# A change to a kernel

A Trainium2 kernel in Tile. Each change is traced through the code before it is run; then its result is given, and at the end why.

## The inputs

From the reference program:

~~~python
D_MODEL = 1024
BATCH = 1
SEQ = 512
DEPTH = 2
DEC_BATCH = 8
DEC_SEQ = 4
PAST_LEN = 2048
PAGE_SIZE = 128
N_META = 16
N_A_LAYERS = DEPTH // 2
N_B_LAYERS = DEPTH - N_A_LAYERS
RW_HEAD = 64
RW_HEADS = D_MODEL // RW_HEAD
RW_DECAY_LORA = 64
RW_A_LORA = 64
RW_GATE_LORA = 128
GN_EPS = 64e-5
MLA_HEADS = D_MODEL // 128
QK_NOPE = 128
QK_ROPE = 64
V_HEAD = 128
KV_RANK = D_MODEL // 4
Q_RANK = 3 * D_MODEL // 8
ROPE_BASE = 10000.0
Q_BLOCK = 128
ATTN_SCALE = (QK_NOPE + QK_ROPE) ** -0.5
D_FF = 4 * D_MODEL
NORM_EPS = 1e-6
kernel_name = 'rwkv7_mla_yoco_decode_step'
~~~

The reference program's inputs, by name, type and shape:

~~~text
x_prompt: float32 [1, 512, 1024]
x_sample: float32 [8, 4, 1024]
state_wkv: float32 [1, 8, 16, 64, 64]
state_shift: float32 [1, 8, 1024]
cache_latent: float32 [160, 128, 256]
cache_krope: float32 [160, 128, 64]
page_table: int32 [8, 16]
meta_tokens: float32 [16, 1024]
rw_mu: float32 [1, 6, 1024]
rw_wr: float32 [1, 1024, 1024]
rw_wk: float32 [1, 1024, 1024]
rw_wv: float32 [1, 1024, 1024]
rw_wo: float32 [1, 1024, 1024]
rw_w0: float32 [1, 1024]
rw_w1: float32 [1, 1024, 64]
rw_w2: float32 [1, 64, 1024]
rw_a0: float32 [1, 1024]
rw_a1: float32 [1, 1024, 64]
rw_a2: float32 [1, 64, 1024]
rw_g1: float32 [1, 1024, 128]
rw_g2: float32 [1, 128, 1024]
rw_kk: float32 [1, 1024]
rw_ka: float32 [1, 1024]
rw_rk: float32 [1, 16, 64]
rw_lnx_g: float32 [1, 1024]
rw_lnx_b: float32 [1, 1024]
norm_mix: float32 [2, 1024]
norm_ffn: float32 [2, 1024]
ffn_up: float32 [2, 1024, 4096]
ffn_down: float32 [2, 4096, 1024]
kv_norm: float32 [1024]
w_dkv: float32 [1024, 256]
lat_norm: float32 [256]
w_kr: float32 [1024, 64]
w_uk: float32 [256, 8, 128]
w_uv: float32 [256, 8, 128]
w_dq: float32 [1, 1024, 384]
q_norm: float32 [1, 384]
w_uq: float32 [1, 384, 8, 192]
w_o_mla: float32 [1, 1024, 1024]
norm_final: float32 [1024]
~~~

## The kernel

This version passes the check below. Parts that the changes do not touch are left out, as marked.

~~~python
import math
from contextlib import ExitStack, contextmanager
import numpy as np
import concourse.bass as bass
import concourse.tile as tile
from concourse import mybir
F32 = mybir.dt.float32
F32R = mybir.dt.float32r
I32 = mybir.dt.int32
BF16 = mybir.dt.bfloat16
AF = mybir.ActivationFunctionType
ALU = mybir.AluOpType
AX = mybir.AxisListType
PSUM = bass.MemoryType.PSUM
DRAM = bass.MemoryType.DRAM
D = 1024
KT = 8
NMETA = 16
SEQ = 512
TP = SEQ + NMETA
DB = 8
DT = 4
TS = DB * DT
T = TP + TS
TH = T // 2
TA = 256
TPAD = 576
NCH = 9
C = 64
H = 16
NP = 8
NPAGE = 16
PAGE = 128
PAST = NPAGE * PAGE
NH = 8
RANK = 256
QR = 384
ROPE = 64
N1 = TP - NMETA + TS
N1H = N1 // 2
ATTN_SCALE = 192 ** -0.5
DECAY_C = math.exp(-0.5)
NORM_EPS = 1e-6
GN_EPS = 64e-5
VECS = ["mu0", "mu1", "mu2", "mu3", "mu4", "mu5", "w0", "a0", "kk", "ka", "rk", "lng", "lnb",
        "mix0", "mix1", "ffn0", "ffn1", "kvn", "fin"]
VI = {n: i for i, n in enumerate(VECS)}
def _fm(v):
    return np.ascontiguousarray(v.reshape(-1, 128).T)
def _wchunks(w, width=128):
    k, m = w.shape
    return w.reshape(k // 128, 128, m // width, width).transpose(2, 1, 0, 3).reshape(m // width, 128, -1)
# ... lines 53 to 66 left out
    same = (seq[:, None] == seq[None, :]) & (s[:, None] < 48) & (s[None, :] < 48)
# ... lines 68 to 78 left out
def _consts_mla():
# ... lines 80 to 82 left out
    pos = np.concatenate([np.arange(TP), np.tile(PAST + np.arange(DT), DB)]).astype(np.float32)
    ang = (pos[:, None] * inv[None, :]).astype(np.float32).astype(np.float64)
    c["cos"] = np.tile(np.cos(ang).T.astype(np.float32), (4, 1))
    c["sin"] = np.tile(np.sin(ang).T.astype(np.float32), (4, 1))
# ... lines 87 to 93 left out
def _masks_mla():
    q = np.arange(128)
    causal = np.where(q[None, :] <= q[:, None], 0.0, -1e30)
    own = np.zeros((2, 128, 32))
    for g in range(2):
        for r in range(128):
            b, t = 4 * g + r // 32, r % 4
            for k in range(32):
                own[g, r, k] = 0.0 if (k // 4 == b and k % 4 <= t) else -1e30
    m = np.concatenate([np.eye(128), causal, own[0], own[1]], 1)
    return m.astype(mybir.dt.np(BF16))
CONSTS = _consts()
COFF = {}
# ... lines 107 to 110 left out
CW = _o
def lay_out(a):
# ... lines 113 to 118 left out
    vec = [a["rw_mu"][0][m] for m in range(6)] + [a["rw_w0"][0], a["rw_a0"][0], a["rw_kk"][0], a["rw_ka"][0],
           a["rw_rk"][0].reshape(-1), a["rw_lnx_g"][0], a["rw_lnx_b"][0], a["norm_mix"][0], a["norm_mix"][1],
           a["norm_ffn"][0], a["norm_ffn"][1], a["kv_norm"], a["norm_final"]]
# ... lines 122 to 132 left out
    ch += f0
    pad = lambda c: np.concatenate([c, np.zeros(c.shape[:2] + (1024 - c.shape[2],), f)], 2)
    ch.append(_wchunks(a["w_dq"][0]))
    ch.append(_wchunks(a["w_dkv"]))
# ... lines 137 to 149 left out
    r["lorag"] = np.ascontiguousarray(_wchunks(a["rw_g2"][0]))
    st = a["state_wkv"][0].reshape(DB, NP, 2, 64, 64)
    r["state"] = np.ascontiguousarray(st.transpose(2, 4, 1, 0, 3)).reshape(128, NP, DB, 64)
    r["qng"] = _fm(a["q_norm"][0])
    r["latg"] = _fm(a["lat_norm"])
# ... lines 155 to 158 left out
    cl, ck = a["cache_latent"], a["cache_krope"]
    npg = cl.shape[0]
    lt = cl.reshape(npg, 64, 2, 2, 128).transpose(0, 4, 3, 2, 1).reshape(npg, 128, 256)
    kt = ck.reshape(npg, 64, 2, 64).transpose(0, 2, 3, 1).reshape(npg, 128, 64)
# ... lines 163 to 165 left out
    r["pt"] = np.ascontiguousarray(pt.reshape(1, -1))
    r["ptr"] = np.ascontiguousarray(np.repeat(pt.reshape(DB * NPAGE // 2, 2), 64, axis=1).T)
    r["g128"] = np.arange(128).astype(np.int32).reshape(128, 1)
    r["g64"] = (np.arange(128) % 64).astype(np.int32).reshape(128, 1)
    return r
OUT_SHAPES = {
    "o_shift": (128, KT, 9),
    "o_wkvp": (128, NP, 64),
    "o_wkvs": (128, NP, DB, 64),
    "o_lat": (128, 2, T),
    "o_kr": (64, T),
    "o_y": (128, KT, N1),
}
class Kern:
    NA, NB, NS, NM, NC = 21, 10, 9, 36, 22
    EARLY = 2
    wide = TPAD
    ORDER = ["B0 P C0 P D-1 A1 P E0 P"] * NP
    def __init__(self, tc, I, O):
        self.tc, self.nc, self.I, self.O = tc, tc.nc, I, O
        self.es = ExitStack()
        P = lambda **k: self.es.enter_context(tc.tile_pool(**k))
        self.cp = P(name="cp", bufs=1)
        self.wp = P(name="wp", bufs=2)
        self.ps = P(name="ps", bufs=2, space=PSUM)
        self.dr = P(name="dr", bufs=1, space=DRAM)
        self.xp = P(name="xp", bufs=1)
        self.wq, self.wi, self.pumps = [], 0, []
        r8 = lambda i: list(range(i, i + 8))
        up, dn = [r8(32), r8(40), r8(56), r8(72)], [r8(48), r8(64), r8(80), r8(88)]
        e = self.EARLY
        early = sum((up[q] + dn[q] for q in range(e)), [])
        late = up[e] + sum((up[q] + dn[q - 1] for q in range(e + 1, 4)), []) + dn[3]
        wo1 = list(range(28, 32))
        self.wseq = list(range(28)) + wo1 + early + wo1 + early + late
        self.wseq += range(96, I["wall"].shape[0])
        self.nw = len(self.wseq)
        self.npage = I["latT"].shape[0]
    def a(self, name, shape=None, dt=F32):
        return self.ap_.tile(shape or [128, self.wide], dt, tag="a", name=name)
    def b(self, name, shape):
        return self.bq_.tile(shape, F32, tag="b", name=name, bufs=self.nb)
    def s(self, name):
        return self.ap_.tile([128, 2, 64], F32, tag="s", name=name, bufs=self.NS)
    def ring(self, tag, name, shape, bufs, pool=None):
        return (pool or self.rp).tile(shape, F32, tag=tag, name=name, bufs=bufs)
    def f2(self, name, shape, dt=F32R):
        t = self.bq_.tile([shape[0], 2] + shape[1:], dt, tag="b", name=name, bufs=self.nb)
        return t[:, 0], t[:, 1]
    def q(self, st, name, shape):
        return self.a(name, shape) if st else self.ring("r", name, shape, NP)
    def xr(self, name, shape=None):
        return self.ring("x", name, shape or [128, TPAD], 2 * KT)
    def pt(self, p, name, shape=None):
        return self.a(name, shape)
    def keep(self, name, shape=None):
        return self.xp.tile(shape or [128, T], F32, tag="keep", name=name, bufs=KT)
    def c(self, name, shape=None, dt=F32):
        if self.cp_ is None:
            return self.a(name, shape, dt)
        return self.cp_.tile(shape or [128, self.wide], dt, tag="c", name=name)
    def pool(self, name, bufs=1, side=None):
        e = ExitStack()
        return e.enter_context(self.tc.tile_pool(name=name, bufs=bufs, side=side, reuse_waits="tile")), e
    def mm(self, n=TH):
        t = self.ps.tile([128, 1024], F32, tag="mm", name="mm", bufs=2)
        return t.rearrange("p (h n) -> p h n", n=512)[:, :, :n]
    def sm(self):
        return self.ps.tile([128, 512], F32, tag="sm", name="sm", bufs=4)
    def prefetch(self, keep=None):
        if self.wi >= self.nw:
            return
        nc, i = self.nc, self.wi
        self.wi += 1
        raw = self.wp.tile([128, 1024], F32, tag="raw", name=f"raw{i}", bufs=2)
        nc.sync.dma_start(raw, self.I["wall"][self.wseq[i]])
        tile = keep or (lambda n: self.wp.tile([128, 1024], F32R, tag=n, name=f"{n}{i}"))
        hi, lo = tile("whi"), tile("wlo")
        nc.scalar.copy(hi, raw)
        nc.vector.tensor_sub(lo, raw, hi.bitcast(F32))
        self.wq.append((hi, lo))
    def next_w(self, width=128, used=1024):
        while not self.wq:
            self.prefetch()
        hi, lo = self.wq.pop(0)
        self.prefetch()
        return tuple(t[:, :used].rearrange("p (k m) -> p k m", m=width) for t in (hi, lo))
    def mm3(self, v, w, xs, off, n, first=True, last=True):
        nc = self.nc
        wh, wl = w
        for k, (xh, xl) in enumerate(xs):
            for e, (wt, xt) in enumerate(((wh, xh), (wh, xl), (wl, xh))):
                for h in range(2):
                    nc.tensor.matmul(v[:, h, :], wt[:, k, :], xt[:, off + h * n: off + (h + 1) * n],
                                     start=(first and k == 0 and e == 0), stop=(last and k == len(xs) - 1 and e == 2))
    def pmul(self, out, a, b):
        self.nc.gpsimd.tensor_mul(out, a, b)
    def mmk(self, v, w, xs):
        wh, wl = w
        for k, (xh, xl) in enumerate(xs):
            for e, (wt, xt) in enumerate(((wh, xh), (wh, xl), (wl, xh))):
                self.nc.tensor.matmul(v, wt[:, k, :], xt, start=(k == 0 and e == 0), stop=(k == len(xs) - 1 and e == 2))
    def mmf(self, v, lhs, rhs, n, start=True, stop=True):
        for h in range(2):
            self.nc.tensor.matmul(v[:, h, :], lhs, rhs[:, h * n:(h + 1) * n], start=start, stop=stop)
    def vec(self, name, k):
        i = VI[name] * KT + k
        return self.vecs[:, i:i + 1]
    def vecall(self, name):
        return self.vecs[:, VI[name] * KT:(VI[name] + 1) * KT]
    def low(self):
        tc = self.tc
        @contextmanager
        def lane():
            old = tc.cur_priority
            tc.cur_priority = self.lane
            yield
            self.lane = tc.cur_priority
            tc.cur_priority = old
        return lane()
    def pump(self, n):
        while n > 0 and self.pumps:
            try:
                next(self.pumps[0])
                n -= 1
            except StopIteration:
                self.pumps.pop(0)
    def split(self, hi, lo, src, gain=None):
        nc = self.nc
        if gain is None:
            nc.scalar.copy(hi, src)
            nc.vector.tensor_sub(lo, src, hi.bitcast(F32))
        else:
            nc.scalar.activation(hi, src, AF.Copy, scale=gain)
            nc.vector.scalar_tensor_tensor(lo, src, gain, hi.bitcast(F32), ALU.mult, ALU.subtract)
    def rsqrt(self, out, psv, scale, bias, power=-0.5):
        nc = self.nc
        nc.scalar.activation(out.rearrange("p (h n) -> p h n", h=2), psv, AF.Ln, scale=scale, bias=bias)
        nc.scalar.activation(out, out, AF.Exp, scale=power)
    def setup(self):
        nc, cp, I = self.nc, self.cp, self.I
        nc.scalar.preload_act_table_set("natural_log_exp_and_others")
        self.vecs = cp.tile([128, len(VECS) * KT], F32, name="vecs")
        self.cst = cp.tile([128, CW], F32, name="cst")
# ... lines 310 to 318 left out
        self.eps = cp.tile([128, 3], F32, name="eps")
# ... lines 320 to 322 left out
        self.neg = cp.tile([128, 3 * KT], F32, name="neg")
# ... lines 324 to 326 left out
    def rwkv(self):
        nc, tc, I, O, dr = self.nc, self.tc, self.I, self.O, self.dr
        cst = self.k
        ident = cst["ident"]
        hv = lambda t: t[:, :T].rearrange("p (h n) -> p h n", n=TH)
        c9 = lambda t: t.rearrange("p (c n) -> p c n", n=64)
        halves = (slice(0, 64), slice(64, 128))
        W_D = dr.tile([NCH, 128, H, 128], F32, name="W_D")
        R_D = dr.tile([NCH, 128, NP, 64], F32, name="R_D")
        AK_D = dr.tile([NCH, 128, H, 64], F32, name="AK_D")
        V_D = dr.tile([NCH, 128, NP, 64], F32, name="V_D")
        VF_D = dr.tile([NP, 128, T], F32, name="VF_D")
        BV_D = dr.tile([NP, 128, T], F32, name="BV_D")
        A_D = dr.tile([2, 2, 4, 8, 64, 64], F32, name="A_D")
        At_D = dr.tile([2, 8, 64, 64], F32, name="At_D")
        X_D = [dr.tile([2, 2, 4, 8, 32, 32], F32, name=f"X_D{i}") for i in range(2)]
        XT_D = [dr.tile([2, 4, 8, 32, 32], F32, name=f"XT_D{i}") for i in range(2)]
        X16_D = dr.tile([3, 2, 8, 16, 16], F32, name="X16_D")
        LE = self.cp.tile([128, NP, 17], F32, name="LE")
# ... lines 346 to 354 left out
        def pair(name, k):
            return tuple(self.rp.tile([128, T], F32R, tag="x", name=f"{name}{i}{k}", bufs=2 * KT) for i in "hl")
        def mix(m, k, a=0, b=T, t=None):
            t = self.a(f"mx{m}_{k}") if t is None else t
            nc.vector.scalar_tensor_tensor(t[:, a:b], xx[k][:, a:b], self.vec(f"mu{m}", k), xn[k][:, a:b], ALU.mult, ALU.add)
            return t
        def mixs(m, k, hl, a=0, b=T, t=None):
            t = mix(m, k, a, b, t)
            self.split(hl[0][:, a:b], hl[1][:, a:b], t[:, a:b])
        xv = [pair("xv", k) for k in range(KT)]
        V = [self.a(f"V{p}") for p in range(NP)]
# ... lines 366 to 378 left out
        held = lambda n: self.bq_.tile([128, 1024], F32R, tag="b", name=n, bufs=self.nb)
# ... lines 380 to 382 left out
        def values(acc, w, k, i):
            xh, xl = xv[k]
            s = spans[i]
            for p in range(4):
                for e, (wt, xt) in enumerate(((w[0], xh), (w[0], xl), (w[1], xh))):
                    nc.tensor.matmul(acc[p][i], wt[:, k % 2, 128 * p:128 * p + 128], xt[:, s], start=(k == 0 and e == 0), stop=(k == KT - 1 and e == 2))
        def accs():
            acc = []
            for p in range(2):
                t = self.ps.tile([128, 1024], F32, tag="mm", name="mm", bufs=2)
                acc.append((t[:, 0:TA], t[:, 512:512 + T - TA]))
            return acc + [(self.sm()[:, :TA], self.sm()[:, :T - TA]) for p in range(2)]
        def leave(acc, half, i):
            for p in range(4):
                (nc.scalar.copy if p % 2 else nc.vector.tensor_copy)(V[4 * half + p][:, spans[i]], acc[p][i])
# ... lines 398 to 447 left out
        nc.scalar.activation(hv(hg), vg, AF.Exp, scale=-1.0)
# ... lines 449 to 470 left out
        xr, xk = [], []
# ... lines 472 to 475 left out
        for p in range(NP):
# ... lines 477 to 484 left out
            xk.append((self.xp.tile([128, T], F32R, tag="keep", name=f"xkh{p}", bufs=KT), self.a(f"xkl{p}", dt=F32R)))
            mixs(2, p, (xk[p][0], xk[p][1][:, :T]), t=self.a(f"mx2{p}"))
        def inverse(st):
            N = [self.q(st, f"N{st}{i}", [128, 16, 32]) for i in range(2)]
            X = self.b(f"X{st}", [128, 32, 32])
            nc.gpsimd.memset(X, 0.0)
            nc.gpsimd.memset(X.rearrange("p a b -> p (a b)")[:, 0:1024:33], 1.0)
            src = A_D[st].rearrange("q r c s t -> (q r c) s t")
            for i in range(2):
                for b in range(2):
                    nc.sync.dma_start(N[i][64 * b:64 * b + 64], src[:, 32 * b + 16 * i:32 * b + 16 * i + 16, 32 * b:32 * b + 32])
            yield
            for j in range(31):
                n = 31 - j
                tmp = self.a("itmp")[:, :(j + 1) * n].rearrange("p (a b) -> p a b", b=n)
                nr = N[j // 16][:, j % 16:j % 16 + 1, j + 1:32]
                nc.vector.tensor_mul(tmp, X[:, 0:j + 1, j:j + 1].to_broadcast([128, j + 1, n]), nr.to_broadcast([128, j + 1, n]))
                nc.vector.tensor_sub(X[:, 0:j + 1, j + 1:32], X[:, 0:j + 1, j + 1:32], tmp)
                yield
            nc.sync.dma_start(X_D[st].rearrange("b q r c s t -> (b q r c) s t"), X)
            XT = self.b(f"XT{st}", [128, 32, 32])[0:64]
            nc.vector.tensor_copy(XT, X[0:64].rearrange("p s t -> p t s"))
            nc.sync.dma_start(XT_D[st].rearrange("q r c s t -> (q r c) s t"), XT)
            yield
        def inverse_tail():
            t = self.a("N16")
            N = t[0:48, 0:256].rearrange("p (a b) -> p a b", b=16)
            t = self.a("X16")
            X = t[0:48, 0:256].rearrange("p (a b) -> p a b", b=16)
# ... lines 514 to 531 left out
        G = [dict() for _ in range(NP)]
        def sigm(rows, lw2, bias, out_bias, t):
            z = self.mm()
            for h in range(2):
                nc.tensor.matmul(z[:, h, :], lw2[rows], hw[rows, h * TH:(h + 1) * TH], start=True, stop=True)
            nc.scalar.activation(hv(t), z, AF.Exp, scale=-1.0, bias=bias)
            nc.gpsimd.memset(t[:, T:], 0.0)
            nc.scalar.activation(t[:, :T], t[:, :T], AF.Ln, bias=1.0)
            nc.scalar.activation(t[:, :T], t[:, :T], AF.Exp, scale=-1.0, bias=out_bias)
            return t
        def stage_a(p):
            g = G[p]
            lw2 = self.ring("lw", f"lw{p}", [128, 128], 2, self.ap_)
            nc.sync.dma_start(lw2, I["lora2"][p])
            lw, L = self.xr("lw"), self.xr("L")
            sigm(halves[0], lw2, self.neg[:, p:p + 1], self.eps[:, 2:3], lw)
            g["av"] = av = sigm(halves[1], lw2, self.neg[:, KT + p:KT + p + 1], 0.0, self.xr("av"))
            nc.vector.tensor_tensor_scan(L, cst["d0"], lw, 0.0, ALU.mult, ALU.add)
            nc.gpsimd.tensor_sub(lw, L, lw)
            g["lam"] = lam = self.xr("lam")
            nc.scalar.activation(lam, L, AF.Exp, scale=-1.0)
            nc.scalar.activation(L, L, AF.Exp)
            nc.scalar.activation(lw, lw, AF.Exp, scale=-1.0)
            g["ilam"], g["lamp"] = L, lw
            nc.gpsimd.tensor_copy(LE[:, p, 0:8], lam[:, 63:512:64])
            nc.gpsimd.tensor_copy(LE[:, p, 8:17], lam[:, TP - 1:T:DT])
            g["fac"] = fac = self.a("fac")
            nc.vector.tensor_scalar(fac, av, self.vec("ka", p), self.neg[:, 2 * KT + p:2 * KT + p + 1], ALU.mult, ALU.add)
        def stage_b(p):
            g = G[p]
            g["s0"] = s0 = self.a(f"s0_{p}", [128, DB, 64])
            nc.sync.dma_start(s0, I["state"][:, p])
            w = self.next_w()
            kv = self.mm()
            self.mm3(kv, w, xk, 0, TH)
            g["kkr"], g["ks"] = kkr, ks = self.xr(f"kkr{p}"), self.xr("ks")
            nc.gpsimd.memset(kkr[:, T:], 0.0)
            nc.gpsimd.memset(ks[:, T:], 0.0)
            nc.scalar.activation(hv(kkr), kv, AF.Copy, scale=self.vec("kk", p))
            nc.vector.tensor_mul(hv(ks), kv, hv(g["fac"]))
            g["sq"] = sq = g["fac"]
            nc.scalar.square(sq[:, :T], kkr[:, :T])
        def headsum(src):
            z = self.mm()
            self.mmf(z, cst["bd"], src, TH)
            return z
        def stage_c1(p):
            g = G[p]
            z = headsum(g["sq"])
            nrm = self.a("nrm")
            nc.scalar.activation(hv(nrm), z, AF.Ln)
            nc.scalar.activation(nrm[:, :T], nrm[:, :T], AF.Exp, scale=-0.5)
            nc.vector.scalar_tensor_tensor(g["kkr"][:, :T], nrm[:, :T], 1e12, g["kkr"][:, :T], ALU.min, ALU.mult)
        def stage_c2(p):
            g = G[p]
            kkr, ks, av, rs = g["kkr"], g["ks"], g["av"], rr[p]
            g["AK"] = AK = self.b(f"AK{p}", [128, NCH, 2, 64])
            g["QR"] = QR = self.b(f"QR{p}", [128, NCH, 2, 64])
            nc.vector.tensor_mul(QR[:, :, 0, :], c9(kkr), c9(g["lamp"]))
            nc.vector.tensor_mul(av, av, kkr)
            il = c9(g["ilam"])
            for h2, hs in enumerate(halves):
                nc.vector.tensor_mul(AK[hs, :, h2, :], c9(av)[hs], il[hs])
                self.pmul(AK[hs, :, 1 - h2, :], c9(ks)[hs], il[hs])
            nc.vector.tensor_mul(QR[:, :, 1, :], c9(rs), c9(g["lam"]))
            nc.sync.dma_start(R_D[:, :, p, :].rearrange("c k t -> k c t"), QR[:, :, 1, :])
            nc.vector.scalar_tensor_tensor(rs[:, :T], rs[:, :T], self.vec("rk", p), ks[:, :T], ALU.mult, ALU.mult)
            vv = g["av"]
            nc.sync.dma_start(vv[:, :T], VF_D[p])
            z = headsum(rs)
            nc.vector.tensor_mul(hv(vv), z, hv(vv))
            nc.gpsimd.dma_start(BV_D[p], vv[:, :T])
            rr[p] = None
        def stage_d(p):
            g = G[p]
            AK, QR = g["AK"], g["QR"]
            for c0, cn in ((0, 4), (4, 4), (8, 1)):
                sc = self.b(f"sc{p}_{c0}", [128, 4, 2, 128])[:, :cn] if cn > 1 else self.a(f"sc{p}_{c0}", [128, 1, 2, 128])
                m = cst["mask"] if c0 < 8 else cst["maskt"]
                qs = [self.sm(), self.sm()]
                for c in range(cn):
                    for h2, hs in enumerate(halves):
                        nc.tensor.matmul(qs[h2][:, c * 128:(c + 1) * 128], AK[hs, c0 + c].rearrange("p a n -> p (a n)"),
                                         QR[hs, c0 + c].rearrange("p a n -> p (a n)"), start=True, stop=True)
                for h2, hs in enumerate(halves):
                    nc.vector.tensor_mul(sc[:, :, h2, :], qs[h2][:, :cn * 128].rearrange("p (a n) -> p a n", n=128),
                                         m.unsqueeze(1).to_broadcast([128, cn, 128]))
                    if c0 < 8:
                        nc.sync.dma_start(A_D[p // 4, h2, p % 4, c0:c0 + cn].rearrange("c s t -> s c t"), sc[hs, :, h2, 0:64])
                    else:
                        nc.sync.dma_start(At_D[h2, p], sc[hs, 0, h2, 0:64])
                    nc.scalar.copy(sc[hs, :, h2, 0:64], QR[hs, c0:c0 + cn, 0, :])
                nc.gpsimd.dma_start(W_D[c0:c0 + cn, :, 2 * p:2 * p + 2, :].rearrange("c s h t -> s c (h t)"),
                                    sc.rearrange("p c h t -> p c (h t)"))
            ak8 = AK[:, 0:8].rearrange("p c a n -> p c (a n)")
            self.pmul(ak8, ak8, LE[:, p, 0:8].unsqueeze(2).to_broadcast([128, 8, 128]))
            stage_s(p)
            akt = self.b(f"akt{p}", [128, NCH, 128])
            for w in range(3):
                q = self.sm()
                for c in range(3):
                    nc.tensor.transpose(q[:, c * 128:(c + 1) * 128], AK[:, 3 * w + c].rearrange("p a n -> p (a n)"), ident)
                nc.scalar.copy(akt[:, 3 * w:3 * w + 3, :], q[:, :384].rearrange("p (c n) -> p c n", n=128))
            nc.sync.dma_start(AK_D[:, :, 2 * p:2 * p + 2, :].rearrange("c s h k -> s c (h k)"), akt)
            G[p] = None
        TT = [None, None]
        Of = {}
        ch, gate = [[None] * 9, [None] * 9], {}
        def merge(st):
            if st:
                TT[st] = ts = [self.ring("r", f"TT1{i}", [128, 8, 64], NP) for i in range(4)]
            else:
                bt = [self.b(f"TT0{i}", [128, 2, 8, 64]) for i in range(2)]
                TT[st] = ts = [bt[i // 2][:, i % 2] for i in range(4)]
            n12 = [self.q(st, f"n12_{st}{i}", [128, 2, 8, 32]) for i in range(2)]
            xt = [self.q(st, f"xt_{st}{i}", [128, 2, 8, 32]) for i in range(2)]
            rc = lambda v: v.rearrange("r c s t -> s (r c) t")
            ac = lambda v: v.rearrange("p r c t -> p (r c) t")
            for i in range(2):
                for par in range(2):
                    o = 64 * par
                    nc.sync.dma_start(ac(n12[i][o:o + 32]), rc(A_D[st, par, 2 * i:2 * i + 2, :, 0:32, 32:64]))
                    nc.sync.dma_start(ac(xt[i][o:o + 32]), rc(XT_D[st][par, 2 * i:2 * i + 2]))
            for i in range(4):
                for o in (0, 64):
                    nc.gpsimd.memset(ts[i][o + 32:o + 64, :, 0:32], 0.0)
                    for b in range(2):
                        bs = slice(32 * b, 32 * b + 32)
                        nc.sync.dma_start(ts[i][o + 32 * b:o + 32 * b + 32, :, bs], X_D[st][b, o // 64, i].rearrange("c s t -> s c t"))
            yield
            for i in range(2):
                n, x = ac(n12[i]), ac(xt[i])
                z = self.sm()
                for q in range(16):
                    for o in (0, 64):
                        nc.tensor.matmul(z[o + 32:o + 64, 32 * q:32 * q + 32], n[o:o + 32, q, :], x[o:o + 32, q, :], start=True, stop=True)
                zs = self.q(st, "zs", [128, 512])
                for o in (0, 64):
                    nc.scalar.mul(zs[o + 32:o + 64], z[o + 32:o + 64], -1.0)
                yield
                y = self.sm()
                for q in range(16):
                    for o in (0, 64):
                        nc.tensor.matmul(y[o:o + 32, 32 * q:32 * q + 32], zs[o + 32:o + 64, 32 * q:32 * q + 32], ts[2 * i + q // 8][o + 32:o + 64, q % 8, 32:64],
                                         start=True, stop=True)
                for r in range(2):
                    for o in (0, 64):
                        nc.vector.tensor_copy(ts[2 * i + r][o:o + 32, :, 32:64], y[o:o + 32, 256 * r:256 * r + 256].rearrange("p (a b) -> p a b", b=32))
                yield
        def pk(q, n):
            return q[:, 0:64 * n].rearrange("p (a n) -> p a n", n=64)
        def load_chunk(st, c):
            d = ch[st][c] = {"S": [None, None]}
            ps = slice(4 * st, 4 * st + 4)
            if c < 8:
                d["W"] = tuple(self.xr(f"W{st}_{c}{i}", [128, 4, 128]) for i in range(2))
                d["V"] = v = self.xr(f"SUV{st}_{c}", [128, 4, 2, 64])
                d["AK"] = self.xr(f"AKc{st}_{c}", [128, 8, 64])
                d["R"] = self.ring("r", f"R{st}_{c}", [128, 4, 64], NP)
            else:
                d["W"] = tuple(self.a(f"Wt{st}{i}", [128, 4, 128]) for i in range(2))
                d["V"] = v = self.a(f"SUVt{st}", [128, 4, 2, 64])
                d["AK"] = self.a(f"AKt{st}", [128, 8, 64])
                d["R"] = self.a(f"Rt{st}", [128, 4, 64])
            for i in range(2):
                gate[st, c] = nc.sync.dma_start(d["W"][i], W_D[c, :, 8 * st + 4 * i:8 * st + 4 * i + 4, :])
            nc.sync.dma_start(v[64:128, :, 0, :], V_D[c, 64:128, ps, :])
            nc.sync.dma_start(v[0:64, :, 1, :], V_D[c, 0:64, ps, :])
            nc.sync.dma_start(d["AK"], AK_D[c, :, 8 * st:8 * st + 8, :])
            nc.sync.dma_start(d["R"], R_D[c, :, ps, :])
        def together(*gens):
            gens = list(gens)
            while gens:
                for t in list(gens):
                    for _ in range(t[1]):
                        try:
                            next(t[0])
                        except StopIteration:
                            gens.remove(t)
                            break
        def solve(W, V, T_of, prs):
# ... lines 713 to 716 left out
            for i, pr, par in heads:
                nc.tensor.matmul(q[halves[par], i * 64:i * 64 + 64], W[pr // 2][:, 2 * (pr % 2) + par, 0:64], V[:, pr, par, :], start=True, stop=True)
            rb = self.s("rb")
            nc.scalar.copy(rb, pk(q, n))
            yield
            q = self.sm()
            for i, pr, par in heads:
                nc.tensor.matmul(q[halves[par], i * 64:i * 64 + 64], T_of(pr)[halves[par]], rb[halves[par], i, :], start=True, stop=True)
            nc.vector.tensor_scalar_mul(V[halves[0], vs, 0, :], pk(q, n)[halves[0]], -1.0)
            nc.scalar.mul(V[halves[1], vs, 1, :], pk(q, n)[halves[1]], -1.0)
            yield
            return heads, vs
        def chunk(st, c, hf):
            d = ch[st][c]
            W, V, AK, R = (d[k] for k in ("W", "V", "AK", "R"))
# ... lines 732 to 734 left out
            for i, pr, par in heads:
                nc.tensor.matmul(q[halves[par], i * 64:i * 64 + 64], AK[:, 2 * pr + par, :], V[:, pr, par, :], start=True, stop=True)
            SL = self.s("SL")
            p0 = 4 * st + 2 * hf
# ... lines 739 to 743 left out
                    nc.vector.tensor_add(nxt["V"][hs, vs, par, :], pk(q, 2)[hs], SL[hs])
# ... lines 745 to 755 left out
        def chunks(st):
            load_chunk(st, 0)
            load_chunk(st, 1)
            d = ch[st][0]
            for hf in range(2):
                d["S"][hf] = self.s("Sp")
                nc.gpsimd.memset(d["S"][hf], 0.0)
            for par in range(2):
                nc.gpsimd.memset(d["V"][halves[par], :, par, :], 0.0)
            yield
            for c in range(8):
                if c % 4 == 0:
                    for p, t in zip((4 * st, 4 * st + 2), self.f2(f"Of{st}_{c}", [128, 2, TA if c == 0 else T - TA], F32)):
                        Of[p, 64 * c] = t
                live = [chunk(st, c, 0), chunk(st, c, 1)]
                while live:
                    for g in list(live):
                        try:
                            next(g)
                        except StopIteration:
                            live.remove(g)
                    yield
                if c + 2 < 9:
                    load_chunk(st, c + 2)
                if c < 7:
                    ch[st][c] = None
        SQ = self.a("SQ", [128, NP, 2, TS])
        def stage_s(p):
            s0, QR = G[p]["s0"], G[p]["QR"]
            q = self.sm()
            qv = q[:, 0:2 * TS].rearrange("p (m t) -> p m t", t=TS)
            for b in range(DB):
                bs = slice(DT * b, DT * b + DT)
                for hs in halves:
                    nc.tensor.matmul(qv[hs, :, bs], s0[hs, b, :], QR[hs, 8, :, NMETA + DT * b:NMETA + DT * b + DT], start=True, stop=True)
            nc.scalar.copy(SQ[:, p], qv)
        def tail(st):
# ... lines 793 to 795 left out
            QR = self.a("QRt", [128, 4, 2, NMETA])
            RS = self.a("RS", [128, 4, 48])
# ... lines 798 to 810 left out
            for pr, par in heads:
                hs = halves[par]
                nc.tensor.matmul(qv[hs, pr], Sp[pr // 2][hs, pr % 2, :], QR[hs, pr], start=True, stop=True)
            for par in range(2):
                hs = halves[par]
                for i in range(2):
                    nc.vector.tensor_copy(wv[i][hs, :, par, 0:NMETA], qv[hs, 2 * i:2 * i + 2, 0, :])
# ... lines 818 to 828 left out
            for pr, par in heads:
                hs = halves[par]
                o = q[hs, pr * 64:pr * 64 + 48]
                nc.tensor.matmul(o, V[:, pr, par, :], W[pr // 2][:, 2 * (pr % 2) + par, 64:112], start=True, stop=False)
                nc.tensor.matmul(o, ident[hs, 64 * par:64 * par + 64], RS[hs, pr, 0:48], start=False, stop=True)
            for i in range(2):
                nc.scalar.copy(Of[4 * st + 2 * i, TA][:, :, 512 - TA:T - TA], pk(q, 4)[:, 2 * i:2 * i + 2, 0:48])
            yield
        def states(st):
            d = ch[st][8]
            V, AK, Sp = d["V"], d["AK"], d["S"]
            for pr in range(4):
                p = 4 * st + pr
                qa, qb = self.sm(), self.sm()
                s0 = self.a("s0", [128, DB, 64])
                nc.sync.dma_start(s0, I["state"][:, p])
                for par in range(2):
                    hs = halves[par]
                    uvm = self.a("uvm", [128, 9, 64])
                    self.pmul(uvm, V[:, pr, par:par + 1, :].to_broadcast([128, 9, 64]), cst["seqm"].unsqueeze(2).to_broadcast([128, 9, 64]))
                    um = uvm.rearrange("p a b -> p (a b)")
                    nc.tensor.matmul(qb[hs, 0:512], AK[:, 2 * pr + par, :], um[:, 64:576], start=True, stop=True)
                    nc.tensor.matmul(qa[hs, 0:64], AK[:, 2 * pr + par, :], um[:, 0:64], start=True, stop=True)
                Sn = self.a("Sn", [128, 9, 64])
                nc.vector.tensor_add(Sn[:, 0, :], qa[:, 0:64], Sp[pr // 2][:, pr % 2, :])
                nc.vector.tensor_add(Sn[:, 1:9, :], qb.rearrange("p (b n) -> p b n", n=64), s0)
                self.pmul(Sn, Sn, LE[:, p, 8:17].unsqueeze(2).to_broadcast([128, 9, 64]))
                nc.gpsimd.dma_start(O["o_wkvp"][:, p, :], Sn[:, 0, :])
                nc.gpsimd.dma_start(O["o_wkvs"][:, p], Sn[:, 1:9, :])
                yield
        self.lane = tc.cur_priority + 20000
        c0 = chunks(0)
        NPUMP = [0, 0, 0, 0, 4, 4, 4, 4]
        stages = dict(A=stage_a, B=stage_b, C=stage_c1, E=stage_c2, D=stage_d)
        stage_a(0)
        for p in range(NP):
            for o in self.ORDER[p].split():
                if o == "P":
                    self.pump(NPUMP[p])
                    continue
                i = p + int(o[1:])
                if 0 <= i < NP - (o[0] == "D"):
                    stages[o[0]](i)
                    if o[0] == "D" and i == 3:
                        inv0 = inverse(0)
                        next(inv0)
                        self.pumps += [inv0, merge(0)]
        self.pump(99)
        stage_d(NP - 1)
        oo, x = {}, []
        self.x = x
        def out(p, a, b):
            n = b - a
            both = range(2)
            gt = lambda c: tc.issue_after(gate[p // 4, c].ins)
            bv = [self.a(f"bv{p + i}_{a}") for i in both]
            for i in both:
                with gt(2 if a == 0 else 5):
                    nc.sync.dma_start(bv[i][:, :n], BV_D[p + i, :, a:b])
            sh = [128, 2, n]
            cen, sq = self.a("cen", sh), self.a("sqo", sh)
            v = self.mm(n)
            for i in both:
                nc.tensor.matmul(v[:, i, :], cst["bd"], Of[p, a][:, i, :], start=True, stop=True)
            for i in both:
                nc.vector.scalar_tensor_tensor(cen[:, i, :], v[:, i, :], -1.0 / 64, Of[p, a][:, i, :], ALU.mult, ALU.add)
            nc.scalar.square(sq, cen)
            yield
            v = self.mm(n)
            for i in both:
                nc.tensor.matmul(v[:, i, :], cst["bd"], sq[:, i, :], start=True, stop=True)
            nc.scalar.activation(sq, v, AF.Ln, scale=1.0 / 64, bias=self.eps[:, 1:2])
            nc.scalar.activation(sq, sq, AF.Exp, scale=-0.5)
            for i in both:
                nc.vector.scalar_tensor_tensor(cen[:, i, :], cen[:, i, :], self.vec("lng", p + i), sq[:, i, :], ALU.mult, ALU.mult)
                nc.vector.scalar_tensor_tensor(cen[:, i, :], cen[:, i, :], self.vec("lnb", p + i), bv[i][:, :n], ALU.add, ALU.add)
            yield
            v = self.mm(n)
            for i in both:
                lg2 = self.ring("lw", f"lg{p + i}_{a}", [128, 128], 2, self.ap_)
                nc.sync.dma_start(lg2, I["lorag"][p + i])
                nc.tensor.matmul(v[:, i, :], lg2, hg[:, a:b], start=True, stop=True)
            nc.vector.tensor_mul(cen, v, cen)
            f2 = self.f2(f"oo{p}_{a}", [128, 2, n])
            for i in both:
                o = f2[i]
                self.split(o[:, 0], o[:, 1], cen[:, i, :])
                oo[p + i, a] = o
            yield
        def wo0():
            for j in range(4):
                w = self.next_w(256)
                for i in range(2):
                    m = 2 * j + i
                    t = self.keep(f"x{m}")
                    with tc.issue_after(gate[1, 1].ins):
                        nc.sync.dma_start(t[:, :T], I["x"][:, m, :])
# ... lines 926 to 935 left out
        self.rs = self.xp.tile([128, T], F32, name="rs")
# ... lines 937 to 959 left out
        FA, FB, FC = 0, 1, 1
        def run(*gens):
            for g in gens:
                yield from g
        SEG = ((0, TA), (TA, T))
# ... lines 965 to 972 left out
        for _ in range(FA):
            next(f)
        live = run(inv, merge(1))
        for i, _ in enumerate(live):
# ... lines 977 to 979 left out
        for _ in it:
            pass
        c1 = chunks(1)
        for _ in range(21):
# ... lines 984 to 986 left out
        for _ in f:
# ... lines 988 to 992 left out
        def last():
            yield from tail(1)
            together((out(4, TA, T), 1), (out(6, TA, T), 1), (fa, 1))
            yield
            yield from states(1)
        together((last(), 1), (fa, 1))
        for _ in wo1(TA, T):
            pass
        rsk.close()
    def begin(self, off, names):
        self.pst = dict(off=off, names=names, acc=None, out={n: [] for n in names})
# ... lines 1004 to 1020 left out
    def stat(self, power):
        s = self.pst
        n = (T - s["off"]) // 2
        v = self.mm(n)
        self.mmf(v, self.k["ones"], s["acc"], n)
        r = self.a("rstd")
        self.rsqrt(r[:, :2 * n], v, 1.0 / D, self.eps[:, 0:1], power)
        return r
    def stat_seg(self, a, b):
        n = b - a
        nc, v = self.nc, self.mm(n)
        nc.tensor.matmul(v[:, 0, :], self.k["ones"], self.acc[:, a:b], start=True, stop=True)
        nc.scalar.activation(self.rs[:, a:b], v[:, 0, :], AF.Ln, scale=1.0 / D, bias=self.eps[:, 0:1])
        nc.scalar.activation(self.rs[:, a:b], self.rs[:, a:b], AF.Exp, scale=-1.0)
# ... lines 1035 to 1064 left out
    def ffn(self, l, off, nxt):
# ... lines 1066 to 1068 left out
        hv = lambda t: t[:, :n2].rearrange("p (h n) -> p h n", n=n)
        SEG = ((0, TA), (TA, T)) if l == 0 else ((off, off + n), (off + n, T))
# ... lines 1071 to 1102 left out
        def down(hid, last):
            for m in range(KT):
                w = self.next_w()
                v = self.mm(n)
                self.mm3(v, w, hid, 0, n)
                t = self.c("fd")
                nc.vector.tensor_mul(hv(t), v, hv(rs[0]))
                nc.vector.tensor_add(x[m][:, off:T], x[m][:, off:T], t[:, :n2])
                if last:
                    self.post(m)
# ... lines 1113 to 1125 left out
    def mla(self):
        nc, tc, I, O, x = self.nc, self.tc, self.I, self.O, self.x
        ident = self.k["ident"]
        mp = self.mp
        mk = mp.tile([128, 320], BF16, name="mk")
        nc.sync.dma_start(mk, I["maskm"])
        idb, causal = mk[:, 0:128], mk[:, 128:256]
        sml = mp.tile([128, 8], F32, name="sml")
# ... lines 1134 to 1136 left out
        ptt = mp.tile([1, DB * NPAGE], I32, name="ptt")
        nc.sync.dma_start(ptt, I["pt"])
        idx = mp.tile([128, DB * NPAGE // 2 + 1], I32, name="idx")
# ... lines 1140 to 1144 left out
        pidx = mp.tile([128, DB * NPAGE + 1], I32, name="pidx")
# ... lines 1146 to 1153 left out
        rot = mp.tile([128, 128], F32, name="rot")
        nc.sync.dma_start(rot, I["constm"][:, 2 * T:])
        def hv(t, n, off=0):
            return t[:, off:off + 2 * n].rearrange("p (h n) -> p h n", n=n)
        def rope(dst, src, off, n):
            v = self.mm(n)
            self.mmf(v, rot, src, n)
            t = self.c("rt")
            nc.vector.tensor_mul(hv(t, n), v, hv(sin, n, off))
            nc.vector.tensor_mul(dst[:, :2 * n], src[:, :2 * n], cos[:, off:off + 2 * n])
            nc.vector.tensor_add(dst[:, :2 * n], dst[:, :2 * n], t[:, :2 * n])
# ... lines 1165 to 1178 left out
        xq, xk = self.pst["out"]["mix1"], self.pst["out"]["kvn"]
# ... lines 1180 to 1210 left out
        def latents():
            rl = rms(lat, TH, RANK)
            for m in range(2):
                nc.vector.scalar_tensor_tensor(lat[m][:, :T], lat[m][:, :T], latg[:, m:m + 1], rl[:, :T], ALU.mult, ALU.mult)
                nc.gpsimd.dma_start(O["o_lat"][:, m, :], lat[m][:, :T])
                hi, lo = self.a(f"lath{m}", dt=F32R), self.a(f"latl{m}", dt=F32R)
                self.split(hi[:, :TP], lo[:, :TP], lat[m][:, :TP])
                ls.append((hi, lo))
# ... lines 1219 to 1243 left out
        def page(name):
            return mp.tile([128, 2, 320], F32, tag="page", name=name, bufs=16)
        def half_k(t):
            return t.rearrange("p a b -> p (a b)")[:, 0:512]
        qlT = mp.tile([128, 2, DB, 32], F32, name="qlT")
# ... lines 1249 to 1259 left out
        qrs = mp.tile([128, 2, DB, 32], F32, name="qrs")
# ... lines 1261 to 1265 left out
        latS = mp.tile([32, RANK], F32, name="latS")
# ... lines 1267 to 1270 left out
        olT = mp.tile([128, 2, 2, 128], F32, name="olT")
        KB = [(0, 16)] + [(16 + 128 * i, 128) for i in range(4)]
        kn, V, oo = [], [], [None] * NH
# ... lines 1274 to 1277 left out
        Vm = [mp.tile([80, 256], F32R, name=f"Vm{i}") for i in range(2)]
        Pm = [mp.tile([80, SEQ], F32R, name=f"Pm{i}") for i in range(2)]
# ... lines 1280 to 1314 left out
        def value_block(o, wh, wl, b):
            k0, kw = KB[b]
            for k in range(2):
                lh, ll = ls[k]
                for e, (w, l) in enumerate(((wh, lh), (wh, ll), (wl, lh))):
                    nc.tensor.matmul(o, l[:, k0:k0 + kw], w[:, 2 + k, :], start=(k == 0 and e == 0), stop=(k == 1 and e == 2))
        sp = mp
        def scores(h, i):
# ... lines 1323 to 1325 left out
            pt = self.ps.tile([128, 1024], F32, tag="mm", name="mm", bufs=2)
# ... lines 1327 to 1340 left out
            st = sp.tile([128, 2], F32, tag="pst", name="pst", bufs=6)
# ... lines 1342 to 1347 left out
        def prompt_weights():
            t1, t2, t3 = self.a("PT1", [128, SEQ]), self.a("PT2", [128, SEQ]), self.a("PT3", [128, 256])
            return [None, t1, t2[:, 0:384], t3, t2[:, 384:512]]
# ... lines 1351 to 1364 left out
        def values(h, PT):
            q = self.sm()
            for b in range(5):
                q0 = 128 * (b - 1) if b > 0 else 0
                nc.tensor.matmul(q[:, q0:], V[h // 2][b][:, 128 * (h % 2):128 * (h % 2) + 128], PT[b] if b else Pm[h % 2], start=(b == 0), stop=(b == 4))
            oo[h] = oh, ol = self.a("oh", dt=F32R), self.a("ol", dt=F32R)
            self.split(oh[:, 0:SEQ], ol[:, 0:SEQ], q)
            kn[h] = qs_[h] = rs_[h] = None
# ... lines 1373 to 1388 left out
        def pages():
            page_load()
            return ready.pop(0)
        def sample_group(g):
            sc = []
            mx = sp.tile([128, 8], F32, tag="mx", name="mx", bufs=2)
            sm_ = sp.tile([128, 8], F32, tag="smm", name="smm", bufs=2)
# ... lines 1396 to 1417 left out
            new = sp.tile([128, 32], F32, tag="new", name="new", bufs=2)
# ... lines 1419 to 1427 left out
            PT = []
# ... lines 1429 to 1437 left out
            ptn = sp.tile([32, 128], F32, tag="ptn", name="ptn", bufs=2)
# ... lines 1439 to 1457 left out
            os_ = sp.tile([128, RANK], F32, tag="os", name="os", bufs=2)
# ... lines 1459 to 1464 left out
        def heads():
            late, done = [], []
            for h in range(NH):
                PT = prompt_weights()
# ... lines 1469 to 1484 left out
        AHEAD = 2
# ... lines 1486 to 1523 left out
    def final(self):
        nc, x = self.nc, self.x
        rstd = self.stat(-0.5)
        for k in range(KT):
            y = self.c("y")
            nc.vector.scalar_tensor_tensor(y[:, :N1], x[k][:, NMETA:T], self.vec("fin", k), rstd[:, :N1], ALU.mult, ALU.mult)
            nc.sync.dma_start(self.O["o_y"][:, k, :], y[:, :N1])
# ... lines 1531 to 1548 left out
def collect(r):
    y = r["o_y"].transpose(1, 0, 2).reshape(D, N1).T
    sh = r["o_shift"].transpose(1, 0, 2).reshape(D, 9).T
    lat = r["o_lat"].transpose(1, 0, 2).reshape(RANK, T).T
    kr = r["o_kr"].T
    c = np.ascontiguousarray
    return (c(y[:SEQ])[None], c(y[SEQ:]).reshape(DB, DT, D),
            c(r["o_wkvp"].reshape(2, 64, NP, 64).transpose(2, 0, 3, 1)).reshape(1, 1, H, 64, 64), c(sh[0])[None, None],
            c(lat[:TP])[None], c(kr[:TP])[None],
            c(r["o_wkvs"].reshape(2, 64, NP, DB, 64).transpose(3, 2, 0, 4, 1)).reshape(1, DB, H, 64, 64), c(sh[1:])[None],
            c(lat[TP:]).reshape(DB, DT, RANK), c(kr[TP:]).reshape(DB, DT, ROPE))
def kernel(**inputs):
    import concourse.bacc as bacc
    from concourse.bass_utils import run_bass_kernel_spmd
    arrays = lay_out({k: np.asarray(v) for k, v in inputs.items()})
    nc = bacc.Bacc("TRN2", target_bir_lowering=False, num_devices=1)
    I = {n: nc.dram_tensor(n, a.shape, mybir.dt.from_np(a.dtype), kind="ExternalInput").ap() for n, a in arrays.items()}
    O = {n: nc.dram_tensor(n, s, F32, kind="ExternalOutput").ap() for n, s in OUT_SHAPES.items()}
    with tile.TileContext(nc) as tc:
        Kern(tc, I, O).run()
    r = run_bass_kernel_spmd(nc, [arrays], core_ids=[0])
    return collect(r.results[0])
~~~

## The check

Each version is built for the chip and then run in the instruction-level simulator with its race detector on. The run must end, and the outputs must be finite and agree with the reference within bounds. A version can fail by a data race, a semaphore race, a deadlock, NaN or inf, wrong values, a read of memory that it has not written, or a refusal by the build. The simulator fills memory that was never written with NaN and refuses most reads of bytes that still belong to an earlier tile. Tile gives a tile its slot at its first write; tiles of one tag take their slots in the order in which the code first writes them, while other ready work may be reordered; a deadlock over slots is found when the kernel is built.

## Change 1, to the kernel above

~~~diff
--- before.py
+++ after.py
@@ -178,9 +178,11 @@
 }
 class Kern:
     NA, NB, NS, NM, NC = 21, 10, 9, 36, 22
-    EARLY = 2
+    EARLY, C0 = 2, 0
     wide = TPAD
-    ORDER = ["B0 P C0 P D-1 A1 P E0 P"] * NP
+    FRONT = "K0 A0 K1 X0 K2"
+    ORDER = ["B0 C0 A1 P E0 P X1 K3 P D-1 P"] * NP
+    NPUMP = [0, 0, 0, 0, 4, 4, 4, 4]
     def __init__(self, tc, I, O):
         self.tc, self.nc, self.I, self.O = tc, tc.nc, I, O
         self.es = ExitStack()
@@ -219,7 +221,7 @@
     def pt(self, p, name, shape=None):
         return self.a(name, shape)
     def keep(self, name, shape=None):
-        return self.xp.tile(shape or [128, T], F32, tag="keep", name=name, bufs=KT)
+        return self.xp.tile(shape or [128, TPAD], F32, tag="keep", name=name, bufs=KT)
     def c(self, name, shape=None, dt=F32):
         if self.cp_ is None:
             return self.a(name, shape, dt)
@@ -543,32 +545,38 @@
             g = G[p]
             lw2 = self.ring("lw", f"lw{p}", [128, 128], 2, self.ap_)
             nc.sync.dma_start(lw2, I["lora2"][p])
-            lw, L = self.xr("lw"), self.xr("L")
+            lw, L = self.a("lw"), self.a("L")
             sigm(halves[0], lw2, self.neg[:, p:p + 1], self.eps[:, 2:3], lw)
-            g["av"] = av = sigm(halves[1], lw2, self.neg[:, KT + p:KT + p + 1], 0.0, self.xr("av"))
+            g["av"] = av = sigm(halves[1], lw2, self.neg[:, KT + p:KT + p + 1], 0.0, self.a("av"))
             nc.vector.tensor_tensor_scan(L, cst["d0"], lw, 0.0, ALU.mult, ALU.add)
             nc.gpsimd.tensor_sub(lw, L, lw)
-            g["lam"] = lam = self.xr("lam")
+            g["L"], g["lw"] = L, lw
+        def stage_x(p):
+            g = G[p]
+            L, lw, av = g["L"], g["lw"], g["av"]
+            g["lam"] = lam = self.a("lam")
             nc.scalar.activation(lam, L, AF.Exp, scale=-1.0)
             nc.scalar.activation(L, L, AF.Exp)
             nc.scalar.activation(lw, lw, AF.Exp, scale=-1.0)
             g["ilam"], g["lamp"] = L, lw
             nc.gpsimd.tensor_copy(LE[:, p, 0:8], lam[:, 63:512:64])
             nc.gpsimd.tensor_copy(LE[:, p, 8:17], lam[:, TP - 1:T:DT])
-            g["fac"] = fac = self.a("fac")
+            g["fac"] = fac = self.keep("fac")
             nc.vector.tensor_scalar(fac, av, self.vec("ka", p), self.neg[:, 2 * KT + p:2 * KT + p + 1], ALU.mult, ALU.add)
+        def stage_k(p):
+            w = self.next_w()
+            v = self.mm()
+            self.mm3(v, w, xk, 0, TH)
+            G[p]["K"] = k = self.xr(f"k{p}")
+            nc.gpsimd.memset(k[:, T:], 0.0)
+            nc.scalar.copy(hv(k), v)
         def stage_b(p):
             g = G[p]
-            g["s0"] = s0 = self.a(f"s0_{p}", [128, DB, 64])
+            g["s0"] = s0 = self.keep(f"s0_{p}", [128, DB, 64])
             nc.sync.dma_start(s0, I["state"][:, p])
-            w = self.next_w()
-            kv = self.mm()
-            self.mm3(kv, w, xk, 0, TH)
-            g["kkr"], g["ks"] = kkr, ks = self.xr(f"kkr{p}"), self.xr("ks")
-            nc.gpsimd.memset(kkr[:, T:], 0.0)
-            nc.gpsimd.memset(ks[:, T:], 0.0)
-            nc.scalar.activation(hv(kkr), kv, AF.Copy, scale=self.vec("kk", p))
-            nc.vector.tensor_mul(hv(ks), kv, hv(g["fac"]))
+            g["kkr"], g["ks"] = kkr, ks = self.keep(f"kkr{p}"), g["K"]
+            nc.scalar.activation(kkr, ks, AF.Copy, scale=self.vec("kk", p))
+            nc.vector.tensor_mul(ks[:, :T], ks[:, :T], g["fac"][:, :T])
             g["sq"] = sq = g["fac"]
             nc.scalar.square(sq[:, :T], kkr[:, :T])
         def headsum(src):
@@ -578,7 +586,7 @@
         def stage_c1(p):
             g = G[p]
             z = headsum(g["sq"])
-            nrm = self.a("nrm")
+            nrm = self.keep("nrm")
             nc.scalar.activation(hv(nrm), z, AF.Ln)
             nc.scalar.activation(nrm[:, :T], nrm[:, :T], AF.Exp, scale=-0.5)
             nc.vector.scalar_tensor_tensor(g["kkr"][:, :T], nrm[:, :T], 1e12, g["kkr"][:, :T], ALU.min, ALU.mult)
@@ -621,7 +629,7 @@
                     else:
                         nc.sync.dma_start(At_D[h2, p], sc[hs, 0, h2, 0:64])
                     nc.scalar.copy(sc[hs, :, h2, 0:64], QR[hs, c0:c0 + cn, 0, :])
-                nc.gpsimd.dma_start(W_D[c0:c0 + cn, :, 2 * p:2 * p + 2, :].rearrange("c s h t -> s c (h t)"),
+                nc.scalar.dma_start(W_D[c0:c0 + cn, :, 2 * p:2 * p + 2, :].rearrange("c s h t -> s c (h t)"),
                                     sc.rearrange("p c h t -> p c (h t)"))
             ak8 = AK[:, 0:8].rearrange("p c a n -> p c (a n)")
             self.pmul(ak8, ak8, LE[:, p, 0:8].unsqueeze(2).to_broadcast([128, 8, 128]))
@@ -858,13 +866,13 @@
                 yield
         self.lane = tc.cur_priority + 20000
         c0 = chunks(0)
-        NPUMP = [0, 0, 0, 0, 4, 4, 4, 4]
-        stages = dict(A=stage_a, B=stage_b, C=stage_c1, E=stage_c2, D=stage_d)
-        stage_a(0)
+        stages = dict(A=stage_a, B=stage_b, C=stage_c1, E=stage_c2, D=stage_d, K=stage_k, X=stage_x)
+        for o in self.FRONT.split():
+            stages[o[0]](int(o[1:]))
         for p in range(NP):
             for o in self.ORDER[p].split():
                 if o == "P":
-                    self.pump(NPUMP[p])
+                    self.pump(self.NPUMP[p])
                     continue
                 i = p + int(o[1:])
                 if 0 <= i < NP - (o[0] == "D"):
@@ -872,9 +880,9 @@
                     if o[0] == "D" and i == 3:
                         inv0 = inverse(0)
                         next(inv0)
-                        self.pumps += [inv0, merge(0)]
+                        self.pumps += [inv0, merge(0)] + [c0] * self.C0
+        stage_d(NP - 1)
         self.pump(99)
-        stage_d(NP - 1)
         oo, x = {}, []
         self.x = x
         def out(p, a, b):
~~~

### Trace

1. Inventory, in diff order.
 - Class constants: `C0 = 0`, `FRONT = "K0 A0 K1 X0 K2"`, a new `ORDER`, and `NPUMP` moved to the class.
 - `keep`: default shape goes from `[128, T]` to `[128, TPAD]`, that is 560 to 576 floats, with tag "keep", `bufs=KT` and pool `xp`.
 - `stage_a`: lw, L and av move from tag "x" to tag "a". Its second half becomes `stage_x`, with lam in "a" and `fac` moved from "a" to "keep".
 - `stage_k` is new: weight, `mm` PSUM tile, product with `xk`, result in an "x" tile `k{p}`.
 - `stage_b`: s0 and kkr go to "keep"; ks is the K tile, scaled in place.
 - `stage_c1`: nrm goes to "keep".
 - `stage_d`: the W_D store moves from the gpsimd queue to the scalar queue.
 - Driver: runs FRONT first, appends `[c0] * self.C0`, and calls `stage_d(NP - 1)` before `pump(99)`.

2. Names and stage order. FRONT gives K0, A0, K1, X0, K2. For p=0 the order is B0 C0 A1 E0 X1 K3, and D-1 gives i=-1, skipped. For p=4 it is B4 C4 A5 E4 X5 K7 D3. For p=7 it is B7 C7, then A8 skipped, E7, X8 and K10 skipped, D6; D7 follows the loop. Every B finds `G[p]["K"]`: K0 to K2 come from FRONT and K3 to K7 from p=0 to 4. `g["L"]` and `g["lw"]` are set by A before X. No missing key appears. `stage_d` sets `G[p] = None` only after E of that p, so nothing reads a dead entry.

3. Written bytes of the new K tile. `nc.gpsimd.memset(k[:, T:], 0.0)` covers columns 560 to 575, and `hv(k)` covers 0 to 559. `nc.scalar.activation(kkr, ks, ...)` therefore reads 576 written columns and fills all of kkr. `ks[:, :T]` times `fac[:, :T]` leaves the zero tail. `c9(kkr)` needs 576 columns, which explains the wider `keep`. The fac write from `av` is full width, and av's tail is `memset(t[:, T:], 0.0)` and then read: written. No NaN source here.

4. Operand legality. The scalar copy reads PSUM and writes fp32 SBUF, which ScalarE may do. GpSimd touches only SBUF in `stage_k` and `stage_x`. The W_D store is a plain fp32 copy, so an ACT-queue DMA is allowed: no cast and no accumulate. Its reader in `load_chunk` is ordered by a completion semaphore that Tile generates. This closes without a fault.

5. Who holds the "keep" slots when X0 writes fac? Just before these stages, the `for p in range(NP)` loop runs `self.xp.tile([128, T], F32R, tag="keep", name=f"xkh{p}", bufs=KT)` for p=0 to 7. `mixs(2, p, (xk[p][0], ...))` writes each one, through `self.split`. That is eight tiles, xkh0 to xkh7, in pool `xp`, tag "keep". `keep` asks for the same pool and the same tag with `bufs=KT`, and KT = 8. All eight slots are taken.

6. When is the first of those slots free? A slot is released after all accessors of its tile. `stage_k` calls `self.mm3(v, w, xk, 0, TH)`, and `mm3` loops `for k, (xh, xl) in enumerate(xs)`, so every K stage reads all eight xkh tiles. The last such call is K7, traced at p=4. Hence no xkh slot is free before K7's matmuls finish. Formerly this role was held by `stage_b(7)`, and fac, s0, kkr and nrm were in "a" or "x", so no "keep" tile printed in that stretch needed a slot before the last read; `keep(f"x{m}")` in `wo0` came afterwards.

7. First new "keep" write in code order: X0, `fac = self.keep("fac")`, then `nc.vector.tensor_scalar(fac, av, ...)`. This is the next tile of the tag after the eight xkh. It waits for K7's matmuls. Then s0_0, kkr0 and nrm queue behind it on the same tag.

8. Could K7 run ahead of fac0, since other ready work may be reordered? Its dependences are wq tiles, `k7` in tag "x", and a PSUM tile from `self.mm()`. Tag "mm" has `bufs=2`, and its tiles are first written in code order: K0, A0 twice, K1, K2, C0's headsum, A1 twice, E0's headsum, K3, and so on to K7. C0's is `self.mmf(z, cst["bd"], src, TH)` with `src = g["sq"]`, and `g["sq"] = sq = g["fac"]`. So the C0 matmul reads fac0 after `nc.scalar.square(sq[:, :T], kkr[:, :T])`, and kkr0 is itself a "keep" tile.

9. The cycle written out: fac0 first write waits for a release of an xkh slot; that release waits for K7's matmuls; K7's mm tile must be first written after C0's mm tile; C0's matmul waits for the square into fac0; that waits for fac0's slot. Even K3, at p=0, sits behind C0 in the "mm" order, so it cannot start. No schedule breaks this: only K0, A0, K1, K2 can complete, and K3 to K7 still read every xkh.

10. Could an unseen line release xkh sooner or change the list? Parts of the loop that fills `xk` are left out, but the append of the xkh tiles is printed, and `mixs` and `mm3` index all eight. `bufs=KT` is printed at both uses. The left-out lines cannot shorten the reads in `mm3`.

11. Remaining places. Tag "a" now also holds lw, L, av and lam for up to two p, beside eight xkl, in `NA` = 21 slots; whether that alone fits depends on lines left out. Moving `pump(99)` after `stage_d(NP - 1)` does no harm: inverse(0) and merge(0) read A_D[0] only, produced by p=0 to 3, which is done. `[c0] * 0` adds nothing.

12. Space. The "keep" growth is 16 floats, 64 bytes, times 8 slots = 512 bytes per partition. The total cannot be formed from printed lines, and the growth is small, so a refusal for space is only a small possibility.

13. Weighing. The slot cycle of steps 5 to 9 holds on every order and is met while slots are being given out, before any simulation; nothing numeric can come before it. The forecast is a deadlock over "keep" slots, found at the build.

Verdict before the run: it deadlocks (chance of passing: 4 in 100).

### Result

The version deadlocked.

~~~text
DeadlockException: Deadlock detected!
Tile lw3_2188 (needed by I-2189, InstDMACopy from kernel.py::547) is waiting for a slot of tag 'lw' of pool 'ap' (bufs=2); all of that tag's slots are held by lw1_1870, lw2_1987.
Tile fac_1797 (needed by I-1798, InstTensorScalarPtr from kernel.py::565) is waiting for a slot of tag 'keep' of pool 'xp' (bufs=8); all of that tag's slots are held by xkh0_1038, xkh1_1125, xkh2_1212, xkh3_1299, xkh4_1386, xkh5_1473, xkh6_1560, xkh7_1647.
Tile whi21_2035 (needed by I-2037, InstTensorCopy from kernel.py::246) is waiting for a slot of tag 'whi' of pool 'wp' (bufs=2); all of that tag's slots are held by whi19_1801, whi20_1918.
Tile raw23_2435 (needed by I-2436, InstDMACopy from kernel.py::243) is waiting for a slot of tag 'raw' of pool 'wp' (bufs=2); all of that tag's slots are held by raw21_2033, raw22_2234.
If the tiles on a line above must be live at the same time, raise bufs= for their tag or give some of them another tag.
  line 1575, in kernel: with tile.TileContext(nc) as tc:
~~~

## Trying a fix

Steps 5 to 9 found it: fac_1797 is X0's `fac`, and xkh0_1038 to xkh7_1647 are the eight holders of tag 'keep'. The 'lw', 'whi' and 'raw' lines follow from the stall. The four new "keep" tiles need slots that do not wait on K7.

~~~diff
--- before.py
+++ after.py
@@ -222,5 +222,5 @@
         return self.a(name, shape)
     def keep(self, name, shape=None):
-        return self.xp.tile(shape or [128, TPAD], F32, tag="keep", name=name, bufs=KT)
+        return self.xp.tile(shape or [128, T], F32, tag="keep", name=name, bufs=KT)
     def c(self, name, shape=None, dt=F32):
         if self.cp_ is None:
@@ -562,5 +562,5 @@
             nc.gpsimd.tensor_copy(LE[:, p, 0:8], lam[:, 63:512:64])
             nc.gpsimd.tensor_copy(LE[:, p, 8:17], lam[:, TP - 1:T:DT])
-            g["fac"] = fac = self.keep("fac")
+            g["fac"] = fac = self.xr("fac")
             nc.vector.tensor_scalar(fac, av, self.vec("ka", p), self.neg[:, 2 * KT + p:2 * KT + p + 1], ALU.mult, ALU.add)
         def stage_k(p):
@@ -573,7 +573,7 @@
         def stage_b(p):
             g = G[p]
-            g["s0"] = s0 = self.keep(f"s0_{p}", [128, DB, 64])
+            g["s0"] = s0 = self.xr(f"s0_{p}", [128, DB, 64])
             nc.sync.dma_start(s0, I["state"][:, p])
-            g["kkr"], g["ks"] = kkr, ks = self.keep(f"kkr{p}"), g["K"]
+            g["kkr"], g["ks"] = kkr, ks = self.xr(f"kkr{p}"), g["K"]
             nc.scalar.activation(kkr, ks, AF.Copy, scale=self.vec("kk", p))
             nc.vector.tensor_mul(ks[:, :T], ks[:, :T], g["fac"][:, :T])
@@ -587,5 +587,5 @@
             g = G[p]
             z = headsum(g["sq"])
-            nrm = self.keep("nrm")
+            nrm = self.xr("nrm")
             nc.scalar.activation(hv(nrm), z, AF.Ln)
             nc.scalar.activation(nrm[:, :T], nrm[:, :T], AF.Exp, scale=-0.5)
~~~

Tag "x" has 16 slots and lost lw, L, av and lam. At C of p it holds three K tiles, fac, two s0, kkr and nrm: eight. No tile grows, and `keep` returns to its old width. The risk is "a": eight xkl, seven tiles around A1, SQ, and likely a few unseen ones in 21 slots. The later D-1 also keeps two AK and QR pairs in "b". Both likely fit. Chance of passing: 77 in 100.

The patched version passed the check.

The pass confirms that "keep" was the only slot fault that stopped the build, and that "a" and "b" suffice; it was not run on a chip. The patch cures the fault. It gives up the change's move of four tiles to "keep". Restoring the width of `keep` was not tested alone, so nothing shows it was needed. The forecast's count of eight holds for p = 1 to 5; at p = 0 and p = 6 it is seven, and at p = 7 it is six.

## Why change 1 failed

A tile cannot take a slot whose release depends on that tile itself. Here that dependence rests on two rules of the check: a slot is given at the first write, and tiles of one tag are first written in code order, here also in PSUM tag "mm".

On a chip. The build stops while the instructions are being ordered, so no program exists and nothing reaches a chip.

The trace in hindsight. The forecast before the run was right, and steps 5 to 9 decided it.

Step 11 is false where it says that "inverse(0) and merge(0) read A_D[0] only". `merge` also loads `XT_D[st]` and `X_D[st]`, which `inverse` writes.

Step 11 also left open whether tag "a" fits in `NA` = 21. The patched version passed with lw, L, av and lam still in "a", which settles it for that version. It put `keep` back to its old width, so it says nothing of the growth that step 12 counted.

To carry over. When a change moves tiles into a tag whose slots are all held, find the last use of each holder. Then check whether that use waits for the new tile, through its data or through the order of first writes in another tag such as PSUM "mm". If this is so for every holder, the new tile never gets a slot.
